# A change to a kernel

A Trainium2 kernel in raw Bass. Each change is traced through the code before it is run; then its result is given, and at the end why.

## The inputs

From the reference program:

~~~python
D_MODEL = 1024
BATCH = 1
SEQ = 512
DEPTH = 2
DEC_BATCH = 1
DEC_SEQ = 64
PAST_LEN = 512
CHUNK = 64
N_A_LAYERS = DEPTH // 2
N_B_LAYERS = DEPTH - N_A_LAYERS
M_HEADS = 8
M_DV = D_MODEL // M_HEADS
M_DK = M_DV // 2
M_IN = 2 * M_HEADS * M_DK + 2 * D_MODEL + 2 * M_HEADS
A_HEADS = 8
A_DH = D_MODEL // (2 * A_HEADS)
N_BUCKETS = 32
MAX_DISTANCE = 128
Q_BLOCK = 128
D_FF = -(-8 * D_MODEL // (3 * 256)) * 256
EPS = 1e-6
NEG_BIG = -1e30
kernel_name = 'yoco_mlstm_diffattn_stream_step'
_drawn_inputs = setup_inputs
def setup_inputs(seed: int = 0) -> dict:
    key = jax.random.key(seed)
    ks = jax.random.split(key, 40)
    def nrm(k, shape, scale):
        return jax.random.normal(k, shape, jnp.float32) * scale
    def gain(k, shape):
        return 1.0 + nrm(k, shape, 0.02)
    fan = D_MODEL ** -0.5
    b_in = nrm(ks[12], (N_A_LAYERS, M_HEADS), 0.1)
    b_f = jnp.linspace(3.0, 6.0, M_HEADS, dtype=jnp.float32)[None, :] + nrm(ks[13], (N_A_LAYERS, M_HEADS), 0.1)
    return {
        'x_prompt': nrm(ks[0], (BATCH, SEQ, D_MODEL), 1.0),
        'x_sample': nrm(ks[1], (DEC_BATCH, DEC_SEQ, D_MODEL), 1.0),
        'c_prompt': nrm(ks[2], (BATCH, D_MODEL), 1.0),
        'c_sample': nrm(ks[3], (DEC_BATCH, D_MODEL), 1.0),
        'state_mlstm_C': nrm(ks[4], (N_A_LAYERS, DEC_BATCH, M_HEADS, M_DK, M_DV), 0.1),
        'state_mlstm_n': nrm(ks[5], (N_A_LAYERS, DEC_BATCH, M_HEADS, M_DK), 0.1),
        'state_mlstm_m': jax.random.uniform(ks[6], (N_A_LAYERS, DEC_BATCH, M_HEADS), jnp.float32, 0.0, 2.0),
        'cache_k': nrm(ks[7], (DEC_BATCH, PAST_LEN, A_HEADS, 2, A_DH), 1.0),
        'cache_v': nrm(ks[8], (DEC_BATCH, PAST_LEN, A_HEADS, 2 * A_DH), 1.0),
        'ada_w': nrm(ks[9], (DEPTH, D_MODEL, 6 * D_MODEL), 0.5 * fan),
        'ada_b': nrm(ks[10], (DEPTH, 6 * D_MODEL), 0.02),
        'norm_g': gain(ks[11], (DEPTH, 2, D_MODEL)),
        'mlstm_w_in': nrm(ks[14], (N_A_LAYERS, D_MODEL, M_IN), fan),
        'mlstm_b_gates': jnp.concatenate([b_in, b_f], axis=-1),
        'mlstm_head_g': gain(ks[15], (N_A_LAYERS, M_HEADS, M_DV)),
        'mlstm_w_out': nrm(ks[16], (N_A_LAYERS, D_MODEL, D_MODEL), fan),
        'kv_norm_g': gain(ks[17], (D_MODEL,)),
        'w_k': nrm(ks[18], (D_MODEL, D_MODEL), fan),
        'w_v': nrm(ks[19], (D_MODEL, D_MODEL), fan),
        'k_norm_g': gain(ks[20], (A_DH,)),
        'attn_w_q': nrm(ks[21], (N_B_LAYERS, D_MODEL, D_MODEL), fan),
        'q_norm_g': gain(ks[22], (N_B_LAYERS, A_DH)),
        'attn_lambda': nrm(ks[23], (N_B_LAYERS, 4, A_DH), 0.1),
        'attn_head_g': gain(ks[24], (N_B_LAYERS, 2 * A_DH)),
        'attn_w_o': nrm(ks[25], (N_B_LAYERS, D_MODEL, D_MODEL), fan),
        'rel_bias': nrm(ks[26], (N_BUCKETS, A_HEADS), 0.5),
        'ffn_w_gate': nrm(ks[27], (DEPTH, D_MODEL, D_FF), fan),
        'ffn_w_up': nrm(ks[28], (DEPTH, D_MODEL, D_FF), fan),
        'ffn_w_down': nrm(ks[29], (DEPTH, D_FF, D_MODEL), D_FF ** -0.5),
    }
def setup_inputs(seed=0):
    import zlib
    import numpy as np
    out = dict(_drawn_inputs(seed))
    spreads = {}
    factors = {'mlstm_head_g': 8.0,
     'kv_norm_g': 2.85,
     'k_norm_g': 2.943,
     'q_norm_g': 8.0,
     'attn_head_g': 99.202,
     'cache_v': 35.438}
    for name, (base, spread) in spreads.items():
        noise = np.random.default_rng([zlib.crc32(name.encode()), seed]).standard_normal(out[name].shape)
        drawn = base * np.exp(spread * noise) if base else spread * noise
        out[name] = __import__('jax').numpy.asarray(drawn.astype(out[name].dtype))
    for name, factor in factors.items():
        out[name] = (out[name] * factor).astype(out[name].dtype)
    return out
~~~

## The kernel

This version passes the check below. Parts that the changes do not touch are left out, as marked.

~~~python
import math
from contextlib import ExitStack
import numpy as np
import concourse.bass as bass
from concourse import mybir
F32 = mybir.dt.float32
F32R = mybir.dt.float32r
ALU = mybir.AluOpType
ACT = mybir.ActivationFunctionType
AX = mybir.AxisListType
P = 128
D = 1024
KT = D // P
TP, TS = 512, 64
T = TP + TS
HT = T // 2
# ... lines 17 to 23 left out
FH = FT // 2
# ... lines 25 to 30 left out
U_GATES, U_Q, U_K, U_V, U_O, U_OUT = 0, 1, 5, 9, 17, 25
U_FFN0 = 33
FFN_HALF = 2 * FH + KT
U_AK = U_FFN0 + 2 * FFN_HALF
U_AQ0, U_AV, U_AQ, U_AO = U_AK + 8, U_AK + 10, U_AK + 16, U_AK + 24
U_FFN1 = U_AK + 32
def down_units():
    return [f + hf * FFN_HALF + 2 * FH for f in (U_FFN0, U_FFN1) for hf in range(2)]
def is_down(u):
    return any(d <= u < d + KT for d in down_units())
def stream_index(u):
    d = sum(1 for v in range(u) if is_down(v))
    if is_down(u):
        return d
# ... lines 45 to 51 stand in the diff
NSMALL = S_ADAB + 192
A_IN, A_HN, A_FFN0, A_KV, A_Q, A_O, A_FFN1 = range(7)
BUF = [0, 1, 0, 1, 0, 0, 1]
SHIFT = [0, 0, 1, 0, 1, 0, 1]
N_IN, N_FFN0, N_KV, N_FFN1 = range(4)
GATE_A, SH_B, GATE_B, LAYER = 2, 3, 5, 6
# ... lines 58 to 64 left out
        self.eng, self.sem, self.n, self.turns = eng, sem, 0, 0
# ... lines 66 to 68 left out
    def wait(self, but=0):
        self.eng.wait_ge(self.sem, self.turns + (self.n - but))
def loop(eng, count, body, steps=None, per_turn=0):
    if count == 1:
        body(0)
        return
    start = steps.n if steps else 0
    with eng.Fori(0, count) as i:
        if steps:
            steps.turns = i * per_turn
        body(i)
# ... lines 80 to 86 stand in the diff
        psum = ctx.enter_context(nc.psum_tensor("psum", [P, 8, 512], F32))
        base = -(-nc.sbuf_base // 32) * 32
        top = [base]
        def at(name, shape, offset, dt=F32):
            return nc.alloc_sbuf_tensor_at(name, shape, dt, offset=offset)
        def new(name, shape, dt=F32):
            off = top[0]
            top[0] += -(-int(np.prod(shape[1:])) * 4 // 32) * 32
            return at(name, shape, off, dt)
# ... lines 96 to 98 left out
        buf_at = [top[0], top[0] + 2 * half_act]
# ... lines 100 to 106 left out
        ada_ring = new("ada_ring", [P, 2, KT, P])
        cst = new("cst", [P, NCONST])
        sml = new("sml", [P, NSMALL])
        mod = new("mod", [P, 12 * KT, 2])
        gain = new("gain", [P, 4, KT, 2])
        rstd = new("rstd", [P, T])
        tmp = new("tmp", [P, 6, T])
# ... lines 114 to 117 left out
        tiny = new("tiny", [P, 200])
        slab = ctx.enter_context(nc.sbuf_tensor("slab", [P, (top[0] - base) // 4], F32))
        del slab
        act = [[at(f"act{b}_{part}", [P, KT, TW], buf_at[b] + i * half_act, F32R)
                for i, part in enumerate(("hi", "lo"))] for b in range(2)]
        ada_first = at("ada_first", [P, 6, 2, KT, P], arena)
        xr = at("xr", [P, KT, T], buf_at[1])
        oh_sb = at("oh_sb", [32, LINE], buf_at[1] + half_act)
        tab_sb = at("tab_sb", [32, H], buf_at[1] + half_act + LINE * 4)
        off = buf_at[1] + half_act + LINE * 4 + 32
# ... lines 128 to 134 stand in the diff
        vm = at("vm", [P, TT, H, 130], off + (8 * T + TT * H * DK) * 4)
        assert (8 * T + TT * H * (DK + 130)) * 4 <= 2 * FH * T * 4
        long_rows = at("long_rows", [H, 4, T], buf_at[1])
        qw = at("qw", [P, 4, TW], buf_at[1] + 4 * TW * 4)
        dec = at("dec", [P, H, TW], buf_at[1] + half_act)
# ... lines 140 to 143 left out
        mix_hi = at("mix_hi", [P, 4, MK, HT], buf_at[0], F32R)
        mix_lo = at("mix_lo", [P, 2, MK, HT], buf_at[0] + 4 * MK * HT * 4, F32R)
# ... lines 146 to 186 left out
        mean_sq = cst[:, C_MEAN:C_MEAN + 1].broadcast_to([P, P])
        LAMC, VEC = tiny[:, 0:1], tiny[:, 1:2]
        halves = lambda bank, lo=0, n=HT: psum[:, bank:bank + 2, lo:lo + n]
        as2 = lambda ap: ap.rearrange("p (a b) -> p a b", a=2)
        def head_part(part, h, c0=0, c1=T):
            return (early_hi, early_lo)[part][h][:, c0:c1] if h < 4 else act[BUF[A_O]][part][:, h, c0:c1]
        cond_ready, params_ready, line_in = sem("cond_ready"), sem("params_ready"), sem("line_in")
        x_in_sem = [sem(f"x_in{c}") for c in range(4)]
        mod_first = sem("mod_first")
        line_stored, line_done, line_mm = sem("line_stored"), sem("line_done"), sem("line_mm")
        line_back, line_spread = sem("line_back"), sem("line_spread")
        ada_first_in = [sem(f"ada_first_in{g}") for g in range(ADA_START // 2)]
# ... lines 199 to 205 stand in the diff
        evac = [sem(f"evac{s}") for s in range(2)]
        v_tail = sem("v_tail")
        sq_ready, acc_done, ms_ready, ms_read, y0_ready, rstd_ready = (
# ... lines 209 to 249 left out
        def product_used(eng, hf, g):
# ... lines 251 to 253 left out
            else:
                eng.wait_ge(unit_done, U_FFN1 + hf * FFN_HALF + 2 * FH + 2 * n + 2)
        def ring_free(eng, hf, g):
            if g >= 4:
                product_used(eng, hf, g - 4)
            else:
                eng.wait_ge(unit_done, U_FFN1 + hf * FFN_HALF + 2 * FH - (g < 2))
# ... lines 261 to 263 left out
        row = lambda r, c0=0, c1=T: (short_rows if r < R_A else long_rows)[:, r % 4, c0:c1]
        acol = tiny[:, 8:48].rearrange("p (t h) -> p t h", h=H)
        wnew = tiny[:, 48:88].rearrange("p (t h) -> p t h", h=H)
        ssq, den5, z5, y5, t5, f5 = (tiny[:, c:c + TT] for c in (88, 93, 98, 103, 108, 113))
# ... lines 268 to 275 left out
        rcol = tiny[:, 120:125]
        zcol, ycol, tcol = tiny[:, 125:130], tiny[:, 130:135], tiny[:, 135:140]
        mx, nmx, den, rec = (tiny[:, c:c + 6].rearrange("p (g c) -> p g c", c=2) for c in (140, 146, 152, 158))
        lam4 = tiny[:, 164:168]
        EPSC = tiny[:, 170:171]
        qgs, ahg = tiny[:, 168:169], tiny[:, 169:170]
# ... lines 282 to 290 stand in the diff
            if u0 // 2 > 0:
                eng.wait_ge(evac[u0 % 2], i + u0 // 2)
        def separate(eng):
            eng.sem_inc(waited, 1)
        @block.sync
        def _(sp):
            def load_unit(u0, i=0):
                src, blocks = (w_down, FH) if is_down(u0) else (w_stream, KT)
                if u0 >= 2:
                    sp.wait_ge(lo_split, i * 2 + (u0 - 1))
                sp.dma_start(raw[:, u0 % 2, 0:blocks * P], src[i * 2 + stream_index(u0)]).then_inc(raw_in[u0 % 2], 16)
            def load_ada(n0, i=0):
                p = (n0 - ADA_START) // 2
# ... lines 304 to 316 stand in the diff
                        load_unit(u0 + j, i)
                        if ada0 is not None:
                            load_ada(ada0 + j, i)
                loop(sp, pairs, pair)
            sp.dma_start(cs_in, cond).then_inc(cond_ready, 16)
            sp.dma_start(oh_sb[:, :], oh_line).then_inc(line_in, 16)
            sp.dma_start(tab_sb[:, :], table).then_inc(line_in, 16)
            for c in range(4):
                sp.dma_start(x[:, 2 * c:2 * c + 2, :], x_in[:, 2 * c:2 * c + 2, :]).then_inc(x_in_sem[c], 16)
            for c0, c1 in ((C_ID, C_MEAN + 1), (C_BLK, C_HEAD), (C_OHC, NCONST)):
                sp.dma_start(cst[:, c0:c1], consts[:, c0:c1]).then_inc(params_ready, 16)
            sp.dma_start(sml[:, :], small).then_inc(params_ready, 16)
            for g in range(KT):
# ... lines 330 to 334 left out
                sp.dma_start(ada_first[:, g % 6].rearrange("p u k c -> p u (k c)"),
                             ada_w[g:g + KT + 1:KT].rearrange("u p n -> p u n")).then_inc(ada_first_in[g], 16)
# ... lines 337 to 341 left out
            for a in range(2):
                if a == 0:
                    sp.wait_ge(c_zero, 1)
                sp.dma_start(c0n[a * DK:(a + 1) * DK, :, a, :], c0n_in[:, a::2, :]).then_inc(c0n_loaded, 16)
            for u in (3, 4):
                load_unit(u)
            load_pairs(5, 2, 18)
            def load_rows(h):
# ... lines 350 to 354 left out
                sp.dma_start(dec[:, h, 0:T], line_dram[h, 1:2, 0:T].broadcast_to([P, T])).then_inc(rows_in[h // 4], 16)
                sp.dma_start(qw[a * DK:(a + 1) * DK, p, P:T], line_dram[h, 2:3, P:T].broadcast_to([DK, T - P])).then_inc(rows_in[h // 4], 16)
            for h in range(H):
                load_unit(U_V + h)
# ... lines 359 to 371 stand in the diff
                if step % 2 == 0:
                    if h == 0:
# ... lines 374 to 377 left out
                    sp.dma_start(line_rep[:, :], line_dram[h, 0:1, :].broadcast_to([P, LINE])).then_inc(line_back, 16)
                else:
                    sp.wait_ge(line_back, 16 * (h + 1))
# ... lines 381 to 392 stand in the diff
            def load_head(h):
                s = h % 2
                if h == 0:
                    sp.wait_ge(ada_mv, 16)
                    sp.wait_ge(unit_done, U_AK)
                    sp.wait_ge(line_spread, 16 * H)
                elif h == 1:
                    sp.wait_ge(unit_done, U_AQ + 2)
                else:
                    sp.wait_ge(av_done, 5 * (h - 1))
                sp.dma_start(bias_p[s][:, :], bass.AP(line_dram.tensor, h * P * LINE + 191, [[LINE - 1, P], [1, 512]])).then_inc(stream_in[s], 16)
                for c in range(2):
                    sp.dma_start(bias_s[c * TS:(c + 1) * TS, s],
                                 bass.AP(line_dram.tensor, h * P * LINE + 63, [[LINE - 1, TS], [1, T]])).then_inc(stream_in[s], 16)
                sp.dma_start(kc_sb[s][:, :], kcache[h]).then_inc(stream_in[s], 16)
                sp.dma_start(vc_sb[s][:, :, :].rearrange("p k e -> p (k e)"), vcache[h]).then_inc(stream_in[s], 16)
# ... lines 409 to 412 left out
            def load_out(n):
# ... lines 414 to 416 left out
                sp.dma_start(raw[:, u % 2, 0:KT * P].rearrange("p (u n) -> p u n", u=2),
                             w_stream[m:m + 2, :, c:c + 512].rearrange("u p n -> p u n")).then_inc(raw_in[u % 2], 16)
# ... lines 419 to 446 left out
        def _(pool):
            steps = Steps(pool, pool_step)
            def split_unit(u0, i=0, parts=None, used=None, pieces=1):
# ... lines 450 to 455 left out
                elif u0 >= 2 and parts is None:
                    pool.wait_ge(unit_done, i * 2 + (u0 - 1))
# ... lines 458 to 541 left out
        def _(pe):
            mm = pe.matmul
            def project(u0, i, parts, nk=KT, shift=0, ready=None, bank=None, k0=0, k1=None, weights=None, free=None):
                s = u0 % 2
                weights = weights or w_parts[s]
                b = 2 * s if bank is None else bank
                if k0 == 0:
                    pe.wait_ge(lo_split, i * 2 + (u0 + 1))
                    if free:
                        free()
                    else:
                        wait_evac(pe, u0, i)
                for k in range(k0, nk if k1 is None else k1):
                    if ready:
                        pe.wait_ge(ready[0], ready[1] + k)
                    for n, (wp, ap) in enumerate(SPLIT3):
                        for half in range(2):
                            n_cols = HT + 2 * (half and shift)
                            last = mm(psum[:, b + half, 0:n_cols], weights[wp][:, k, :],
                                      parts[ap][:, k, half * HT:half * HT + n_cols],
                                      start=(k == 0 and n == 0), stop=(k == nk - 1 and n == 2))
                if k1 is None:
                    last.then_inc(unit_done, 1)
            def matvec(rows, w, done):
                for k in range(KT):
                    for j in range(4):
                        r = slice(32 * j, 32 * j + 32)
                        last = mm(by_unit(rows[r]), cs_col(k), w(k)[:, :, r], start=(k == 0), stop=(k == KT - 1))
                last.then_inc(done, 1)
            def modulate(p):
# ... lines 572 to 581 stand in the diff
                    for kp in range(4):
                        u = u0 + 4 * nh + kp
                        s = u % 2
# ... lines 585 to 601 left out
                        last.then_inc(unit_done, 1)
# ... lines 603 to 716 left out
            for h in range(H):
# ... lines 718 to 728 left out
                if h == 1:
                    pe.wait_ge(mod_ready, 1)
# ... lines 731 to 739 left out
            pe.wait_ge(mod_ready, 2)
# ... lines 741 to 754 left out
            def out_pair(hf, n):
# ... lines 756 to 801 left out
                last_tile(0, 1, b0).then_inc(unit_done, 2)
            def ffn_last():
                for hf in range(2):
                    f = U_FFN1 + hf * FFN_HALF
                    feed, ready = act[BUF[A_FFN1]], (lo_ready[A_FFN1], 2)
                    if hf == 0:
                        project(f, 0, feed, shift=1, ready=ready, bank=4, free=lambda: pe.wait_ge(o_x, 5), k1=KT - 2)
# ... lines 809 to 813 left out
                        project(f + 1, 0, feed, shift=1, k0=4)
                    else:
                        project(f, 0, feed, shift=1)
                        project(f + 1, 0, feed, shift=1)
                    def hidden_pair(i):
                        project(f + 2, i, act[BUF[A_FFN1]], shift=1)
                        project(f + 3, i, act[BUF[A_FFN1]], shift=1)
                    loop(pe, FH - 1, hidden_pair)
                    for n in range(KT // 2):
                        out_pair(hf, n)
            def ffn(u0, a, norm, hid0):
                for hf in range(2):
                    f = u0 + hf * FFN_HALF
                    project(f, 0, act[BUF[a]], shift=1, ready=(lo_ready[a], 2) if hf == 0 else None)
                    if hf == 0:
# ... lines 829 to 846 stand in the diff
                    loop(pe, KT // 2 - 1, down_pair)
            ffn(U_FFN0, A_FFN0, N_FFN0, 0)
# ... lines 849 to 887 left out
            pe.wait_ge(mod_ready, 4)
# ... lines 889 to 917 left out
            def query_part(n, i0, i1):
# ... lines 919 to 935 left out
                elif i1 == 48:
                    last.then_inc(unit_done, 1)
# ... lines 938 to 997 left out
            def out_part(f):
# ... lines 999 to 1013 left out
                if c == 3:
                    last.then_inc(unit_done, 1)
# ... lines 1016 to 1025 left out
            parts = iter(range(16))
# ... lines 1027 to 1072 left out
            last.then_inc(unit_done, 1)
            for n, banks in ((5, 4), (6, 4), (7, 0)):
                pe.wait_ge(lo_split, U_AO + n + 1)
                for j in range(2):
# ... lines 1077 to 1080 left out
                    last.then_inc(unit_done if j else o_done, 1)
            ffn_last()
        @block.scalar
        def _(sa):
# ... lines 1085 to 1098 left out
            def shift_hi(a, c):
                af(act[BUF[a]][0][:, :, T:TW], mod[:, c * KT:(c + 1) * KT, :], ACT.Copy).then_inc(hi_ready[a], 1)
# ... lines 1101 to 1110 left out
            for tile, k0, k1 in ((cs_tiles[0], 0, 4), (cs_tiles[1], 4, 7), (cs_tiles[2], 7, 8)):
                af(tile[:, :, 0:2], cs_in[:, k0:k1, :], ACT.Silu).then_inc(silu_ready, 1)
# ... lines 1113 to 1126 left out
            sa.wait_ge(unit_done, 1)
            af(as2(row(R_IG)), psum[0:H, 0:2, 0:HT], ACT.Identity, bias=sml[0:H, S_BG:S_BG + 1])
            af(as2(row(R_F)), psum[32:32 + H, 0:2, 0:HT], ACT.Identity,
               bias=sml[32:32 + H, S_BG:S_BG + 1]).then_inc(evac[0], 1)
# ... lines 1131 to 1135 left out
            for m in range(8):
                u = U_Q + m
                sa.wait_ge(unit_done, u + 1)
# ... lines 1139 to 1149 left out
            def mixer_values(nh):
                sa.wait_ge(unit_done, U_V + 4 * nh + 4)
# ... lines 1152 to 1192 left out
            for h in range(H + 1):
# ... lines 1194 to 1204 left out
                if h < H:
                    u = U_O + h
                    sa.wait_ge(unit_done, u + 1)
# ... lines 1208 to 1231 left out
            def hidden(c0, u0):
                def tile(i, first=False):
                    sa.wait_ge(evac[1], i + (u0 // 2 + 1))
                    if not first:
                        sa.wait_ge(hf_ready, i + c0)
                    for g, a0, a1 in grp:
                        last = af(tmp[:, 4, a0:a1], tmp[:, 2, a0:a1], ACT.Silu, bias=shift_sb[:, 0, g:g + 1])
                    last.then_inc(sg_ready, 1)
                    sa.wait_ge(hf_ready, i + (c0 + 1))
                    separate(sa)
                    af(hid[0][:, i, :], tmp[:, 5, :], ACT.Copy).then_inc(hhi_ready, 1)
                tile(0, first=c0 == 0)
                loop(sa, FH - 1, lambda i: tile(i + 1))
# ... lines 1245 to 1254 left out
            def hidden_mixed(hf):
                c0, u0 = FH * (2 + hf), U_FFN1 + hf * FFN_HALF
                def tile(i, odd, between=(), first=False):
                    if first:
                        sa.wait_ge(first_gate, 1)
                    else:
                        sa.wait_ge(evac[1], i + (u0 // 2 + 1))
                    sa.wait_ge(hf_ready, i + c0)
                    for g, a0, a1 in grp:
                        last = af(tmp[:, 4, a0:a1], tmp[:, 2, a0:a1], ACT.Silu, bias=shift_sb[:, 0, g:g + 1])
                    last.then_inc(sg_ready, 1)
                    for g in between:
                        ring_part(hf, g)
                    sa.wait_ge(hf_ready, i + (c0 + 1))
                    separate(sa)
                    af(hid[0][:, i, :], tmp[:, 5 if odd else 1, :], ACT.Copy).then_inc(hhi_ready, 1)
                def two_tiles(i, between=()):
                    tile(i * 2 + 1, True)
                    for m, row_ in enumerate((0, 1)):
                        sa.wait_ge(mix_sum, i * 3 + (3 * MK * hf + 1 + 2 * m))
                        af(mix_hi[:, 2 * m:2 * m + 2, i, :], as2(tmp[:, row_, :]), ACT.Copy).then_inc(mix_hi_ready, 1)
                    tile(i * 2 + 2, False, between)
                tile(0, False, first=hf == 0)
                loop(sa, MK - 1, two_tiles)
                two_tiles(MK - 1, (0, 1, 2))
# ... lines 1280 to 1290 left out
                        ring_part(hf, g + 4)
            sa.wait_ge(mod_ready, 2)
# ... lines 1293 to 1298 stand in the diff
            sa.wait_ge(mod_ready, 4)
            shift_hi(A_Q, LAYER)
            feed(U_FFN0 + FFN_HALF + 2 * FH, N_KV, [(A_KV, kv_gain), (A_Q, gain_of(2))])
# ... lines 1302 to 1323 left out
            def att_values_out(nh):
                sa.wait_ge(unit_done, U_AV + 4 * nh + 4)
# ... lines 1326 to 1382 left out
            def z_prompt(h):
                af(tmp[:, 1, 0:TP], psum[:, 6, :], ACT.Identity, bias=EPSC, scale=D / P).then_inc(oz_ready, 1)
# ... lines 1385 to 1389 left out
            def head_hi(h):
# ... lines 1391 to 1394 left out
                elif h == 4:
                    sa.wait_ge(unit_done, U_AO)
# ... lines 1397 to 1443 left out
            sa.wait_ge(unit_done, U_FFN1 + FFN_HALF)
# ... lines 1445 to 1455 left out
        def _(ve):
# ... lines 1457 to 1460 left out
            def set_gain(n, c):
                return stt(out=gain[:, n], in0=mod[:, 8 * c:8 * c + 8, :], scalar=1.0,
                           in1=sml[:, S_NG + 16 * n:S_NG + 16 * n + 16].rearrange("p (m g) -> p m g", g=2),
                           op0=ALU.add, op1=ALU.mult)
            def modulation(n0, n1, done, norm=None):
                p, units = (n0 - ADA_START) // 2, n1 - n0
                cols = rstd[:, 0:32 * units]
                ve.wait_ge(ada_mv, p + units // 2)
                steps(ve.transpose(cols, pair_rows(p, units // 2)))
                steps.wait()
                last = tt_(mod[:, n0:n1, :], by_unit(cols)[:, :, 0:2],
                           sml[:, S_ADAB + 2 * n0:S_ADAB + 2 * n1].rearrange("p (m g) -> p m g", g=2), ALU.add)
                if norm:
                    steps(last)
                    steps.wait()
# ... lines 1476 to 1488 stand in the diff
                steps(stt(out=t, in0=t, scalar=-0.5, in1=z, op0=ALU.mult, op1=ALU.mult))
                steps.wait()
# ... lines 1491 to 1509 left out
            def shift_lo(a, c):
                ve.wait_ge(hi_ready[a], 1)
                tt_(act[BUF[a]][1][:, :, T:TW], mod[:, 8 * c:8 * c + 8, :], act[BUF[a]][0][:, :, T:TW].bitcast(F32),
                    ALU.subtract).then_inc(lo_ready[a], 1)
            def scaled_lo(a, scale, m0, i=0):
                m = i * 2 + m0
                ve.wait_ge(hi_ready[a], i * 2 + (m0 + 1 + SHIFT[a]))
                for g, c0, c1 in grp:
                    last = stt(out=act[BUF[a]][1][:, m, c0:c1], in0=x[:, m, c0:c1], scalar=scale(m, g),
                               in1=act[BUF[a]][0][:, m, c0:c1].bitcast(F32), op0=ALU.mult, op1=ALU.subtract)
                last.then_inc(lo_ready[a], 1)
# ... lines 1521 to 1527 stand in the diff
                        ve.wait_ge(unit_done, i * 2 + (u0 + j + 1))
                        for half, a0, a1, g in parts3:
                            xs = x[:, m, half * HT + a0:half * HT + a1]
                            last = stt(out=xs, in0=psum[:, 2 * s + half, a0:a1], scalar=mod[:, i * 2 + (8 * c + j), g:g + 1],
                                       in1=xs, op0=ALU.mult, op1=ALU.add)
                        last.then_inc(evac[s], 1)
                        if feeds:
                            ve.wait_ge(evac[s], i + ((u0 + j) // 2 + 1))
                        for a, scale in feeds:
# ... lines 1537 to 1550 stand in the diff
                    ve.tensor_copy(shift_sb[:, 1, :], psum[:, 1, HT:HT + 2])
                    tt_(as2(tmp[:, 3, :]), halves(0), as2(rstd[:, :]), ALU.mult).then_inc(evac[0], 1)
                    ve.wait_ge(evac[0], i + ((u0 + 1) // 2 + 1))
                    ve.wait_ge(sg_ready, i + (c0 + 1))
                    for g, a0, a1 in grp:
                        last = stt(out=tmp[:, 5, a0:a1], in0=tmp[:, 3, a0:a1], scalar=shift_sb[:, 1, g:g + 1],
                                   in1=tmp[:, 4, a0:a1], op0=ALU.add, op1=ALU.mult)
                    last.then_inc(hf_ready, 1)
# ... lines 1559 to 1575 stand in the diff
            acc_clear()
            for half in range(2):
                ve.wait_ge(line_mm, half + 1)
# ... lines 1579 to 1584 left out
            def first_modulation(m):
# ... lines 1586 to 1588 left out
                steps(tt_(mod[:, m:m + KT + 1:KT, :], by_unit(first_cols[m % 2])[:, :, 0:2],
                          sml[:, S_ADAB:S_ADAB + 4 * KT].rearrange("p (a m g) -> p a m g", a=2, g=2)[:, :, m, :], ALU.add))
# ... lines 1591 to 1631 left out
            def mixer_values(nh):
                ve.wait_ge(unit_done, U_V + 4 * nh + 4)
# ... lines 1634 to 1664 left out
            def weigh_keys(tt):
                n = P if tt < 4 else TS
                ve.wait_ge(ktr_ready, tt + 1)
                tt_(kw[0:n, tt], psum[0:n, 6, :].rearrange("p (h d) -> p h d", h=H),
                    wnew[0:n, tt].unsqueeze(2).broadcast_to([n, H, DK]), ALU.mult).then_inc(kw_ready, 1)
# ... lines 1670 to 1761 left out
            modulation(32, 40, 2, norm=(1, SH_B + 1))
            shift_lo(A_FFN0, SH_B)
# ... lines 1764 to 1777 stand in the diff
            shift_lo(A_Q, LAYER)
            acc_clear(2)
            residual(U_FFN0 + FFN_HALF + 2 * FH, GATE_B, N_KV, [(A_KV, kv_gain), (A_Q, gain_of(2))])
            def kq_raw(c, u):
                s = u % 2
                ve.wait_ge(unit_done, u + 1)
# ... lines 1784 to 1845 left out
            for nh in range(2):
                ve.wait_ge(unit_done, U_AV + 4 * nh + 4)
# ... lines 1848 to 1857 left out
            def query_second(n):
                u = U_AQ + n
                ve.wait_ge(unit_done, u + 1)
# ... lines 1861 to 1893 left out
            def part_to_x(f):
                n, c = divmod(f, 4)
                m, half = 2 * OUT_PARTS[n][0] + c // 2, c % 2
                if c == 3:
                    ve.wait_ge(unit_done, U_AO + n + 1)
# ... lines 1899 to 1906 left out
            def out_residual():
                for m in range(KT + 1):
                    if m < KT:
                        if m % 2 == 0:
                            ve.wait_ge(o_done, m // 2 + 1)
                        else:
                            ve.wait_ge(unit_done, U_AO + 5 + m // 2)
# ... lines 1914 to 1919 left out
                        if m >= 6:
                            ve.wait_ge(o_x, m + 1)
                            ve.sem_inc(evac[m - 6], 4 + (m == 7))
# ... lines 1923 to 1969 left out
            def hidden_mixed(hf):
                c0, u0 = FH * (2 + hf), U_FFN1 + hf * FFN_HALF
                even, odd = as2(tmp[:, 1, :]), as2(tmp[:, 5, :])
                def tile(i, is_odd, gate_parts=(), up_parts=(), sums=None, first=False):
                    h, bank = tmp[:, 5 if is_odd else 1, :], 4 if first else 2
                    ve.wait_ge(unit_done, i * 2 + (u0 + 1))
                    ve.wait_ge(sg_ready, i + c0)
                    ve.tensor_copy(shift_sb[:, 0, :], psum[:, bank + 1, HT:HT + 2])
                    tt_(as2(tmp[:, 2, :]), halves(bank), as2(rstd[:, :]), ALU.mult).then_inc(first_gate if first else evac[1], 1)
                    for g in gate_parts:
                        ring_rest(hf, g)
                    ve.wait_ge(unit_done, i * 2 + (u0 + 2))
                    ve.wait_ge(hid_ready, i + c0)
                    ve.tensor_copy(shift_sb[:, 1, :], psum[:, 1, HT:HT + 2])
                    tt_(as2(tmp[:, 3, :]), halves(0), as2(rstd[:, :]), ALU.mult).then_inc(evac[0], 1)
                    ve.wait_ge(evac[0], i + ((u0 + 1) // 2 + 1))
                    ve.wait_ge(sg_ready, i + (c0 + 1))
                    for g, a0, a1 in grp:
                        last = stt(out=h[:, a0:a1], in0=tmp[:, 3, a0:a1], scalar=shift_sb[:, 1, g:g + 1],
                                   in1=tmp[:, 4, a0:a1], op0=ALU.add, op1=ALU.mult)
                    last.then_inc(hf_ready, 1)
                    ve.wait_ge(hf_ready, i + (c0 + 1))
                    if sums:
                        sums()
                    for g in up_parts:
                        ring_rest(hf, g)
                    ve.wait_ge(hhi_ready, i + (c0 + 1))
                    tt_(hid[1][:, i, :], h, hid[0][:, i, :].bitcast(F32), ALU.subtract).then_inc(hid_ready, 1)
                def two_tiles(i, gate_parts=(), up_parts=()):
                    done = lambda n: i * 2 + (2 * MK * hf + n)
                    summed = lambda n: i * 3 + (3 * MK * hf + n)
                    def first_sums():
                        mix = as2(tmp[:, 0, :])
                        tt_(mix[:, 0], even[:, 1], even[:, 0], ALU.subtract)
                        tt_(mix[:, 1], odd[:, 1], even[:, 1], ALU.subtract).then_inc(mix_sum, 1)
                    tile(i * 2 + 1, True, sums=first_sums)
                    ve.wait_ge(mix_sum, summed(1))
                    tt_(even[:, 1], as2(tmp[:, 0, :])[:, 1], even[:, 0], ALU.add).then_inc(mix_sum, 1)
                    ve.wait_ge(mix_sum, summed(2))
                    tt_(even[:, 0], odd[:, 0], even[:, 1], ALU.subtract).then_inc(mix_sum, 1)
                    ve.wait_ge(mix_hi_ready, done(1))
                    tt_(mix_lo[:, 0:2, i, :], as2(tmp[:, 0, :]), mix_hi[:, 0:2, i, :].bitcast(F32), ALU.subtract).then_inc(mix_lo_ready, 1)
                    ve.wait_ge(mix_hi_ready, done(2))
                    tt_(hid_both[:, :, i * 2, HT:T], even, mix_hi[:, 2:4, i, :].bitcast(F32), ALU.subtract).then_inc(mix_lo_ready, 1)
                    ve.wait_ge(mix_lo_ready, done(2))
                    tile(i * 2 + 2, False, gate_parts, up_parts)
# ... lines 2016 to 2019 left out
            def residual_pairs(hf):
                d0 = U_FFN1 + hf * FFN_HALF + 2 * FH
                first, own, third = (tmp[:, r, c * HT:(c + 1) * HT] for r, c in ((0, 0), (0, 1), (1, 0)))
# ... lines 2023 to 2037 left out
                for g in range(7 * (KT // 2)):
# ... lines 2039 to 2043 left out
                    if j == 2:
# ... lines 2045 to 2052 left out
                        ve.sem_inc(evac[(d0 + m) % 2], 1)
                    elif j == 3:
                        if n > 0:
                            ve.wait_ge(evac[(d0 + m - 1) % 2], (d0 + m - 1) // 2 + 1)
                        tt_(own, b0, first, ALU.add).then_inc(block_read, 1)
# ... lines 2058 to 2068 left out
                    elif j == 6:
# ... lines 2070 to 2072 left out
                        ve.sem_inc(evac[(d0 + m + 1) % 2], 1)
# ... lines 2074 to 2078 left out
def _buckets():
# ... lines 2080 to 2082 left out
    large = exact + (np.log(np.maximum(n, 1).astype(np.float32) / np.float32(exact)) / np.float32(math.log(far / exact))
                     * np.float32(nb - exact)).astype(np.int32)
    return np.where(rel > 0, nb, 0) + np.where(n < exact, n, np.minimum(large, nb - 1))
def _constants():
    c = np.zeros((P, NCONST), np.float32)
    c[:, C_ID:C_ID + P] = np.eye(P)
    c[:, C_MEAN:C_MEAN + P] = 1.0 / D
    c[:, C_BLK:C_BLK + P] = np.kron(np.eye(2), np.ones((64, 64))) / 64
    c[:, C_HEAD:C_HEAD + P] = 1.0 / P
    c[:, C_OHC:C_OHC + 64] = np.eye(8).reshape(1, 64)
    c[:, C_CAUSAL:C_CAUSAL + P] = np.where(np.arange(P)[:, None] > np.arange(P)[None, :], NEG, 0.0)
    c[:, C_SEL2:C_SEL2 + 64] = np.tile(np.eye(64), (2, 1))
    c[:, C_ONE:] = 1.0
    line = (np.arange(32)[:, None] == _buckets()[None, :]).astype(np.float32)
    return c, line
def _by_tile(w):
    k, m = w.shape[0] // P, w.shape[1] // P
# ... lines 2100 to 2105 stand in the diff
    s = np.zeros((P, NSMALL), np.float32)
    s[:, S_NG:S_NG + 64] = np.repeat(_columns(i["norm_g"].reshape(-1)), 2, axis=1)
    s[:, S_KVG:S_KVG + 16] = np.repeat(_columns(i["kv_norm_g"]), 2, axis=1)
    s[:, S_MHG:S_MHG + 8] = i["mlstm_head_g"][0].T
    s[:, S_KG] = np.tile(i["k_norm_g"], 2)
    s[:, S_QG] = np.tile(i["q_norm_g"][0], 2)
# ... lines 2112 to 2115 left out
    s[:, S_LAM:S_LAM + 256] = i["attn_lambda"][0].reshape(1, 256)
    s[:, S_ADAB:] = np.repeat(_columns(i["ada_b"].reshape(-1)), 2, axis=1)
    return s
def _arrays(i):
    w_in = i["mlstm_w_in"][0]
    gates = np.zeros((D, P), np.float32)
    gates[:, 0:8] = w_in[:, 3072:3080]
    gates[:, 32:40] = w_in[:, 3080:3088]
    stream = [_by_tile(gates), _by_tile(w_in[:, 0:1024]), _by_rows(w_in[:, 1024:2048]), _by_tile(w_in[:, 2048:3072]),
              _by_tile(i["mlstm_w_out"][0])]
    down = []
    for l in range(2):
        gate, up = _by_tile(i["ffn_w_gate"][l]), _by_tile(i["ffn_w_up"][l])
        stream.append(np.stack([gate, up], axis=1).reshape(2 * FT, P, D))
        if l == 0:
            stream += [_by_tile(i["w_k"]), _by_rows(i["w_v"]), _by_tile(i["attn_w_q"][0]), _by_tile(i["attn_w_o"][0])]
        for hf in range(2):
            down.append(_by_tile(i["ffn_w_down"][l][hf * FH * P:(hf + 1) * FH * P]))
    consts, line = _constants()
    x = np.concatenate([i["x_prompt"][0], i["x_sample"][0]], axis=0)
# ... lines 2136 to 2148 stand in the diff
    }
_OUTS = {"y": (P, KT, T), "cp": (DK, H * 129), "cs": (DK, H * 129), "m": (H, TS + 1), "k": (P, H, T), "vp": (P, 4, D), "vs": (TS, D)}
def kernel(**inputs):
# ... lines 2152 to 2154 left out
    arrays = {f"in_{n}": np.ascontiguousarray(a) for n, a in _arrays({n: np.asarray(a) for n, a in inputs.items()}).items()}
    ins = [nc.dram_tensor(n, a.shape, mybir.dt.from_np(a.dtype), kind="ExternalInput").ap() for n, a in arrays.items()]
    line = nc.dram_tensor("line", (H, P, LINE), F32, kind="Internal").ap()
    outs = [nc.dram_tensor(f"out_{n}", s, F32, kind="ExternalOutput").ap() for n, s in _OUTS.items()]
    build(nc, *ins, line, *outs)
    r = run_bass_kernel_spmd(nc, [arrays], core_ids=[0]).results[0]
    y, cp, cs, m, k, vp, vs = (np.asarray(r[f"out_{n}"]) for n in _OUTS)
    y = y.transpose(2, 1, 0).reshape(T, D)
    k = k.transpose(2, 1, 0).reshape(T, H, 2, 64)
    vp = vp.transpose(1, 0, 2).reshape(TP, H, P)
# ... lines 2165 to 2169 left out
~~~

## The check

Each version is built for the chip and then run in the instruction-level simulator with its race detector on. The run must end, and the outputs must be finite and agree with the reference within bounds. A version can fail by a data race, a semaphore race, a deadlock, NaN or inf, wrong values, a read of memory that it has not written, or a refusal by the build. The simulator fills memory that was never written with NaN and refuses most reads of bytes that still belong to an earlier tile. The race detector takes semaphore waits and drains, with what follows from them, as order. Queue order serves between TensorE's matmuls and transposes, except in the row-tile case below; on another engine it does not order a compute instruction's write after an earlier compute instruction's read, whatever the distance. It also counts as data races, when nothing orders them, two engines on one PSUM bank and 32-partition quadrant, reads included; two matmuls from different row tiles of one tiling mode into one bank and quadrant; and two Pool instructions in which different Q7 cores both read or both write the same 16 partitions, the cores being counted from each operand's start partition. A wait on an engine's compute instruction covers its earlier compute instructions. Most reads of SBUF or PSUM bytes last written under another tensor's name are refused, padding included.

## Change 1, to the kernel above

~~~diff
--- before.py
+++ after.py
@@ -45,7 +45,7 @@
     moved = 8 if U_AQ0 <= u < U_AV else -2 if U_AV <= u < U_AQ + 2 else 0
     return u - d + moved
 ADA_START = 16
-ADA_QUADS = 48
+ADA_ROWS = 48
 C_ID, C_MEAN, C_BLK, C_HEAD, C_OHC, C_CAUSAL, C_SEL2, C_ONE = 0, 128, 256, 384, 512, 576, 704, 768
 NCONST = 776
 S_NG, S_KVG, S_MHG, S_KG, S_QG, S_AHG, S_BG, S_M0, S_LAM, S_ADAB = 0, 64, 80, 88, 89, 90, 91, 92, 93, 349
@@ -80,7 +80,7 @@
     if steps:
         assert steps.n - start == per_turn, (steps.n - start, per_turn)
         steps.n, steps.turns = start + per_turn * count, 0
-def build(nc, x_in, cond, consts, small, oh_line, table, w_stream, w_down, ada_w, c0n_in, kcache, vcache,
+def build(nc, x_in, cond, cond_rows, consts, small, oh_line, table, w_stream, w_down, ada_w, c0n_in, kcache, vcache,
           line_dram, y_out, cp_out, cs_out, m_out, k_out, vp_out, vs_out):
     with ExitStack() as ctx:
         sem = lambda name: ctx.enter_context(nc.semaphore(name))
@@ -128,7 +128,8 @@
         w_q1 = [at(f"w_q1_{part}", [P, KT, P], off + n * KT * P * 4, F32R) for n, part in enumerate(("hi", "lo"))]
         line_sb = at("line_sb", [H, LINE], off + 2 * KT * P * 4)
         assert 2 * LINE * 4 + 32 + 2 * KT * P * 4 <= half_act
-        ada_quad = at("ada_quad", [P, 4, KT, P], buf_at[1])
+        cond_sb = at("cond_sb", [P, 2 * D], buf_at[1])
+        prod_sb = at("prod_sb", [P, 2, D], buf_at[1] + 2 * D * 4)
         off = arena
         qk = at("qk", [P, 8, T], off)
         kw = at("kw", [P, TT, H, DK], off + 8 * T * 4)
@@ -199,7 +200,9 @@
         ada_in = [sem(f"ada_in{s}") for s in range(2)]
         first_mv, xm_ready, cs_zero, ada_mv = (sem(n) for n in ("first_mv", "xm_ready", "cs_zero", "ada_mv"))
         silu_ready, mod_ready = sem("silu_ready"), sem("mod_ready")
-        quad_in, quad_mv, quad_free, quad_mod = (sem(n) for n in ("quad_in", "quad_mv", "quad_free", "quad_mod"))
+        cond_rows_in, silu_rows_ready = sem("cond_rows_in"), sem("silu_rows_ready")
+        row_in = [sem(f"row_in{s}") for s in range(2)]
+        row_used, row_mod = sem("row_used"), sem("row_mod")
         raw_in = [sem(f"raw_in{s}") for s in range(2)]
         hi_split, lo_split = sem("hi_split"), sem("lo_split")
         unit_done = sem("unit_done")
@@ -282,9 +285,9 @@
         shift_sb = tiny[:, 172:176].rearrange("p (s g) -> p s g", g=2)
         first_rows = lambda g: psum[:, 4 + g % 4, 0:64]
         pair_rows = lambda p, n=1: psum[:, 5, 64 * (p % 8):64 * (p % 8) + 64 * n]
-        quad_rows = psum[:, 4, 0:4 * 32]
+        silu_rows = [psum[:, 4 + 2 * g:6 + 2 * g, :].rearrange("p b n -> p (b n)") for g in range(2)]
+        dots = tiny[:, 176:180]
         first_cols = [tmp[:, 5, 64 * c:64 * c + 64] for c in (1, 2)]
-        quad_cols = tmp[:, 0, 0:4 * 32]
         by_unit = lambda ap: ap.rearrange("p (u c) -> p u c", c=32)
         block = ctx.enter_context(nc.Block())
         def wait_evac(eng, u0, i=0):
@@ -304,13 +307,13 @@
                 if p >= 1:
                     sp.wait_ge(ada_mv, i + p)
                 sp.dma_start(ada_ring[:, n0 % 2].rearrange("p k c -> p (k c)"), ada_w[i * 2 + n0]).then_inc(ada_in[n0 % 2], 16)
-            def load_quad(q, parts):
-                if q == 0:
-                    sp.wait_ge(unit_done, U_OUT + 8)
-                else:
-                    sp.wait_ge(quad_mv, q)
-                for j in parts:
-                    sp.dma_start(ada_quad[:, j].rearrange("p k c -> p (k c)"), ada_w[ADA_QUADS + 4 * q + j]).then_inc(quad_in, 16)
+            def load_row_pair(p0, i=0):
+                for j in range(2):
+                    if p0 == 0:
+                        sp.wait_ge(ada_mv, 16)
+                    else:
+                        sp.wait_ge(row_used, i * 2 + (2 * p0 - 1 + j))
+                    sp.dma_start(ada_ring[:, j].rearrange("p k c -> p (k c)"), ada_w[i * 2 + (ADA_ROWS + 2 * p0 + j)]).then_inc(row_in[j], 16)
             def load_pairs(u0, pairs, ada0=None):
                 def pair(i):
                     for j in range(2):
@@ -359,13 +362,16 @@
                 load_ada(22 + h)
                 load_rows(h)
             load_pairs(U_O, 9, 30)
-            def load_four(u0, q):
-                for j in range(4):
-                    load_unit(u0 + j)
-                    if j >= 1:
-                        load_quad(q, (j - 1,) if j < 3 else (2, 3))
-            for n in range((FH - 1) // 2):
-                load_four(U_FFN0 + 2 + 4 * n, n)
+            def load_tile(u0, p0, i=0):
+                load_unit(u0, i)
+                load_unit(u0 + 1, i)
+                load_row_pair(p0, i)
+            load_unit(U_FFN0 + 2)
+            load_unit(U_FFN0 + 3)
+            sp.wait_ge(unit_done, U_OUT + 8)
+            sp.dma_start(cond_sb[:, :], cond_rows.broadcast_to([P, 2 * D])).then_inc(cond_rows_in, 16)
+            load_row_pair(0)
+            loop(sp, FH - 2, lambda i: load_tile(U_FFN0 + 4, 1, i))
             sp.wait_ge(state_stored, 128)
             def spread_line(step):
                 h = step // 2
@@ -381,12 +387,11 @@
                     sp.dma_start(line_dram[h], line_rep[:, :]).then_inc(line_spread, 16)
             for u in range(55, 63):
                 load_unit(u)
-                if u in (56, 59):
-                    load_quad(5 if u == 56 else 6, range(4))
                 spread_line(u - 55)
+                if u % 2 == 0:
+                    load_row_pair(10 + (u - 56) // 2)
             load_pairs(63, 1)
-            for n in range((FH - 1) // 2):
-                load_four(65 + 4 * n, 7 + n)
+            loop(sp, FH - 1, lambda i: load_tile(65, 14, i))
             for u in range(85, 93):
                 load_unit(u)
                 spread_line(8 + u - 85)
@@ -572,10 +577,6 @@
                 for half in range(2):
                     pe.wait_ge(ada_in[half], 16 * (p + 1))
                 matvec(pair_rows(p), lambda k: ada_ring[:, :, k, :], ada_mv)
-            def modulate_four(q, i=0):
-                pe.wait_ge(quad_in, i * 64 + 64 * (q + 1))
-                pe.wait_ge(quad_free, i + (q + 1))
-                matvec(quad_rows, lambda k: ada_quad[:, :, k, :], quad_mv)
             def project_values(u0, a, tails, ada0=None, between=None, free=None, banks=(range(TT), range(TT))):
                 parts = act[BUF[a]]
                 for nh in range(2):
@@ -829,18 +830,13 @@
                         pe.wait_ge(vn_ready, H)
                         norm_sums(norm)
                     project(f + 1, 0, act[BUF[a]], shift=1)
-                    if hf == 1:
-                        modulate_four(6)
-                    def hidden_four(i):
-                        for j in range(4):
-                            project(f + 2 + j, i * 2, act[BUF[a]], shift=1)
-                        modulate_four(7 * hf, i)
-                    loop(pe, (FH - 1) // 2, hidden_four)
+                    def hidden_pair(i):
+                        project(f + 2, i, act[BUF[a]], shift=1)
+                        project(f + 3, i, act[BUF[a]], shift=1)
+                    loop(pe, FH - 1, hidden_pair)
                     d = f + 2 * FH
                     project(d, 0, hid, nk=FH, ready=(hid_ready, hid0 + FH * hf + 1))
                     project(d + 1, 0, hid, nk=FH)
-                    if hf == 0:
-                        modulate_four(5)
                     def down_pair(i):
                         project(d + 2, i, hid, nk=FH)
                         project(d + 3, i, hid, nk=FH)
@@ -1293,6 +1289,11 @@
             shift_hi(A_FFN0, SH_B)
             feed(U_OUT, N_FFN0, [(A_FFN0, gain_of(1))])
             norm_guess(N_FFN0)
+            sa.wait_ge(cond_rows_in, 16)
+            sa.wait_ge(mod_ready, 3)
+            for b in range(4):
+                last = af(psum[:, 4 + b, :], cond_sb[:, 512 * b:512 * b + 512], ACT.Silu)
+            last.then_inc(silu_rows_ready, 1)
             hidden(0, U_FFN0)
             sa.wait_ge(unit_done, U_FFN0 + FFN_HALF)
             hidden(FH, U_FFN0 + FFN_HALF)
@@ -1476,13 +1477,22 @@
                     last = set_gain(*norm)
                 last.then_inc(mod_ready, 1)
                 ve.wait_ge(mod_ready, done)
-            def modulation_four(q, i=0):
-                ve.wait_ge(quad_mv, i + (q + 1))
-                ve.transpose(quad_cols, quad_rows).then_inc(quad_free, 1)
-                ve.wait_ge(quad_free, i + (q + 2))
-                n0 = ADA_QUADS + 4 * q
-                tt_(mod[:, bass.ds(i * 4 + n0, 4), :], by_unit(quad_cols)[:, :, 0:2],
-                    sml[:, bass.ds(i * 8 + (S_ADAB + 2 * n0), 8)].rearrange("p (m g) -> p m g", g=2), ALU.add).then_inc(quad_mod, 1)
+            def modulation_rows(p0, i=0):
+                if p0 == 0:
+                    ve.wait_ge(silu_rows_ready, 1)
+                else:
+                    ve.wait_ge(row_mod, i + p0)
+                for j in range(2):
+                    ve.wait_ge(row_in[j], i * 16 + 16 * (p0 + 1))
+                    w = ada_ring[:, j].rearrange("p k c -> p (k c)")
+                    for g in range(2):
+                        last = ve.tensor_tensor_reduce(w if g else prod_sb[:, j, :], w, silu_rows[g], 1.0, 0.0, ALU.mult, ALU.add,
+                                                       dots[:, 2 * j + g:2 * j + g + 1])
+                    last.then_inc(row_used, 1)
+                ve.wait_ge(row_used, i * 2 + (2 * p0 + 2))
+                n0 = ADA_ROWS + 2 * p0
+                tt_(mod[:, bass.ds(i * 2 + n0, 2), :], dots.rearrange("p (m g) -> p m g", g=2),
+                    sml[:, bass.ds(i * 4 + (S_ADAB + 2 * n0), 4)].rearrange("p (m g) -> p m g", g=2), ALU.add).then_inc(row_mod, 1)
             def newton(y, z, t, out):
                 steps(tt_(t, y, y, ALU.mult))
                 steps.wait()
@@ -1521,7 +1531,7 @@
             gain_of = lambda n: (lambda m, g: gain[:, n, m, g:g + 1])
             kv_gains = sml[:, S_KVG:S_KVG + 16].rearrange("p (m g) -> p m g", g=2)
             kv_gain = lambda m, g: kv_gains[:, m, g:g + 1]
-            def residual(u0, c, norm=None, feeds=()):
+            def residual(u0, c, norm=None, feeds=(), rows=None):
                 def pair(i):
                     for j in range(2):
                         s, m = (u0 + j) % 2, i * 2 + j
@@ -1537,14 +1547,18 @@
                             scaled_lo(a, scale, j, i)
                         if norm is not None:
                             acc_tile(norm, j, i)
+                    if rows is not None:
+                        modulation_rows(rows, i)
                 loop(ve, KT // 2, pair)
-            def hidden(c0, u0, q0=None):
-                def tile(i, first=False):
+            def hidden(c0, u0, rows):
+                def tile(i, first=False, between=None):
                     ve.wait_ge(unit_done, i * 2 + (u0 + 1))
                     if not first:
                         ve.wait_ge(sg_ready, i + c0)
                     ve.tensor_copy(shift_sb[:, 0, :], psum[:, 3, HT:HT + 2])
                     tt_(as2(tmp[:, 2, :]), halves(2), as2(rstd[:, :]), ALU.mult).then_inc(evac[1], 1)
+                    if between:
+                        between()
                     ve.wait_ge(unit_done, i * 2 + (u0 + 2))
                     if not first:
                         ve.wait_ge(hid_ready, i + c0)
@@ -1559,17 +1573,12 @@
                     ve.wait_ge(hf_ready, i + (c0 + 1))
                     ve.wait_ge(hhi_ready, i + (c0 + 1))
                     tt_(hid[1][:, i, :], tmp[:, 5, :], hid[0][:, i, :].bitcast(F32), ALU.subtract).then_inc(hid_ready, 1)
-                def two_tiles(i):
-                    tile(i * 2 + 1)
-                    tile(i * 2 + 2)
-                    modulation_four(q0, i)
                 tile(0, first=c0 == 0)
-                if q0 is None:
-                    loop(ve, FH - 1, lambda i: tile(i + 1))
+                if rows == 0:
+                    tile(1, between=lambda: modulation_rows(0))
+                    loop(ve, FH - 2, lambda i: tile(i + 2, between=lambda: modulation_rows(1, i)))
                 else:
-                    if q0 > 0:
-                        modulation_four(q0 - 1)
-                    loop(ve, (FH - 1) // 2, two_tiles)
+                    loop(ve, FH - 1, lambda i: tile(i + 1, between=lambda: modulation_rows(rows, i)))
             steps(ve.memset(tiny[:, :], 0.0))
             steps.wait()
             steps(ve.memset(EPSC, EPS))
@@ -1764,14 +1773,12 @@
             acc_clear(1)
             residual(U_OUT, GATE_A, N_FFN0, [(A_FFN0, gain_of(1))])
             modulation(40, 48, 3)
-            ve.sem_inc(quad_free, 1)
             ve.wait_ge(state_stored, 128)
             norm_rstd(N_FFN0)
-            hidden(0, U_FFN0, q0=0)
-            residual(U_FFN0 + 2 * FH, GATE_B)
-            modulation_four(5)
-            hidden(FH, U_FFN0 + FFN_HALF, q0=7)
-            ve.wait_ge(quad_mod, 12)
+            hidden(0, U_FFN0, 0)
+            residual(U_FFN0 + 2 * FH, GATE_B, rows=10)
+            hidden(FH, U_FFN0 + FFN_HALF, 14)
+            ve.wait_ge(row_mod, 24)
             set_gain(3, LAYER + SH_B + 1)
             set_gain(2, LAYER + 1).then_inc(mod_ready, 1)
             ve.wait_ge(mod_ready, 4)
@@ -2100,6 +2107,8 @@
     return w.reshape(k, P, m, P).transpose(2, 1, 0, 3).reshape(m, P, k * P)
 def _by_rows(w):
     return w.reshape(4, 2, P, 2, 512).transpose(3, 0, 2, 1, 4).reshape(8, P, 1024)
+def _by_output(w):
+    return w.T.reshape(-1, P, w.shape[0])
 def _columns(v):
     return v.reshape(-1, P).T
 def _small(i):
@@ -2136,13 +2145,14 @@
     return {
         "x": x.T.reshape(KT, P, T).transpose(1, 0, 2),
         "cond": np.stack([_columns(i["c_prompt"][0]), _columns(i["c_sample"][0])], axis=2),
+        "cond_rows": np.concatenate([i["c_prompt"], i["c_sample"]], axis=1),
         "consts": consts,
         "small": _small(i),
         "oh_line": line,
         "table": i["rel_bias"],
         "w_stream": np.concatenate(stream),
         "w_down": np.concatenate(down),
-        "ada_w": np.concatenate([_by_tile(i["ada_w"][l]) for l in range(2)]),
+        "ada_w": np.concatenate([_by_tile(i["ada_w"][0]), _by_output(i["ada_w"][1])]),
         "c0n": np.concatenate([i["state_mlstm_C"][0, 0], i["state_mlstm_n"][0, 0][:, :, None]], axis=2).transpose(1, 0, 2),
         "kcache": i["cache_k"][0].transpose(1, 2, 3, 0).reshape(H, P, PAST),
         "vcache": i["cache_v"][0].reshape(4, P, H, P).transpose(2, 1, 0, 3).reshape(H, P, 4 * P),
~~~

### Trace

1. Hunks in order.
- `ADA_QUADS` becomes `ADA_ROWS`, still 48.
- `build` gains the input `cond_rows`.
- `ada_quad` (16 KiB at `buf_at[1]`) becomes `cond_sb` (8 KiB) plus `prod_sb` (8 KiB) at the same place.
- The quad semaphores go. `cond_rows_in`, `silu_rows_ready`, `row_in[2]`, `row_used` and `row_mod` come.
- `silu_rows` takes PSUM banks 4-5 and 6-7, and `dots` takes `tiny[:,176:180]`.
- Sync: `load_row_pair` refills `ada_ring`, and the FFN0 load order is rewritten.
- PE: `modulate_four` goes and the hidden loop runs in pairs.
- Scalar: four Silu writes into banks 4-7.
- Vector: `modulation_rows` is called from `hidden` and `residual`, followed by a wait on `row_mod` 24.
- Host: layer-1 `ada_w` is transposed by output, and `cond_rows` is added.

2. Counts. D_FF is 2816, so there are 22 tiles and FH = 11. In `hidden(0)`, `modulation_rows(0)` sits in tile 1, and 9 loop trips cover pairs 1 to 9. `residual` adds pairs 10 to 13 and `hidden(FH)` adds 14 to 23. That is 24 pairs covering mod units 48 to 95, so `ve.wait_ge(row_mod, 24)` is met. Sync loads pair 0, then 1-9 in the loop, 10-13 after units 56, 58, 60 and 62, then 14-23. The sets agree.

3. Are all weight units still loaded? `load_pairs(U_O, 9, 30)` ends at unit 34. Units 35 and 36 are explicit, the 9 trips from 37 reach 54, then come 55-62, 63-64, and 10 trips from 65 reach 84. None is missing. On PE, `hidden_pair` over 10 trips covers f+2 to f+21, as required.

4. Ring refill. Pair p, slot j waits `row_used >= 2p-1+j`. For p=1, j=0 the value 1 marks the use of pair 0's slot 0; j=1 needs 2. At p=5 the values are 9 and 10. At p=23 they are 45 and 46. Each is exactly the use of that slot by the previous pair. `row_in[j]` is waited at 16(p+1), with only one DMA in flight per semaphore, so the full 16 means landed data. Pair 0 waits `ada_mv` 16, after PE's last read of the ring.

5. Can the queues deadlock? After units 37 and 38, sync waits `row_used` 1 and 2. Vector supplies these in tile 1 after unit 35 (`unit_done` 36), which is already loaded. Pair 0 and the condition rows are loaded before that. At u=58, pair 11 waits `row_used` 22, supplied by residual trip 0 after units 55 and 56. Pair 14 waits 28, supplied by trip 3 after 61 and 62, both loaded. Pair 23 waits 46, supplied by tile 9 of the second half after its gate unit 81, loaded as well. No cycle appears. Scalar waits `mod_ready` 3 before its Silu writes; vector raises it before `norm_rstd`, with no dependence on the Silu rows.

6. Memory at `buf_at[1]`. The condition DMA follows `unit_done >= U_OUT + 8` = 33, so PE has finished reading act[1]. A_FFN0 is in act[0]. A_KV overwrites act[1] only after `mod_ready` 4, which follows `row_mod` 24. Scalar's reads of `cond_sb` precede `silu_rows_ready`, on which vector waits, so that chain covers them too.

7. PSUM. The first FFN's projections use banks 0-3. Bank 5's modulation use is ended by `mod_ready` 3. Do `norm_sums`, `norm_guess` or `norm_rstd` for N_FFN0 still read banks 4-7 unordered with the Silu writes? Their bodies are left out, so this remains open and carries no weight. PSUM fp32 writes by Scalar are legal, and the two-bank vector read resembles `halves`. Each product has one PSUM and one SBUF tensor input, within the Trainium skill's PSUM page limit of one PSUM tensor input per VectorE instruction.

8. Values. `_by_output` gives 48 blocks [128, 1024] whose row p holds the weights of output n*128+p. The rows of c are prompt then sample, so `dots[2j+g]` matches `mod[:, n0+j, g]`. The bias slice starts at S_ADAB + 2*n0 and advances by 4 per trip, two columns per unit. The values agree with the old layout.

9. `dots` reuse: pair p's products wait `row_mod` p, so the earlier add has read the four columns. The add itself waits `row_used` 2p+2, which covers all four accumulator outputs. `prod_sb[:, j]` is rewritten only in the next pair, after that same wait. These close.

10. Now the two products inside one j. The line is `ve.tensor_tensor_reduce(w if g else prod_sb[:, j, :], w, silu_rows[g], ...)`. At j=0, g=0 reads `w` = `ada_ring[:, 0]` and writes `prod_sb[:, 0]`. At g=1 the instruction reads `w` and writes its 1024 products back over `w`. Is the write at g=1 ordered after the read at g=0? `row_in[0]` is waited before both. `last.then_inc(row_used, 1)` sits after both, and nothing on vector waits until both j are issued. So there is neither a wait nor a drain between the read and the overwrite.

11. Does queue order or the pipeline flush supply that order? The check states that queue order on an engine other than TensorE does not order a write after an earlier read, whatever the distance. The Trainium skill's VectorE page describes the DRAIN as a start gap and not a visibility fence. Even if the silicon would stream this pair safely, the detector takes only semaphore waits and drains. The same-element overlap within g=1 alone is in place and harmless; the conflict is with g=0, over all 4 KiB per partition of `w`. The surrounding code fits this rule: `first_sums` reads `even[:, 1]`, and `ve.wait_ge(mix_sum, summed(1))` stands before `even[:, 1]` is overwritten.

12. Could another access cover it? The refill DMA waits on `row_used`, which orders later traffic only. The pattern repeats for both j and all 24 pairs, first met at pair 0 in tile 1 of the first FFN half.

13. Weighing: counts, loads, slots, waits and host layout close. The norm's PSUM use is unseen. The unordered overwrite of `w` by g=1 after its read by g=0 exists on every schedule and is met at the first pair. Values would probably be right, but the forecast is that the race detector reports a data race on `ada_ring`.

Verdict before the run: it fails with a data race (chance of passing: 12 in 100).

### Result

The version passed the check.

## Why change 1 passed

A near version failed with a data race:

~~~text
RaceCondition: Single-core race (core 0)
WRITE(prod_sb_78) without proper synchronization with prior op WRITE(prod_sb_78) which is DVE instruction #372, but this WRITE is only synchronized with DVE instructions through #368.
Prior Instruction I-11233 : DVE TENSOR_TENSOR_REDUCE wait:S[row_in0]>=16 out=[dt.float32@prod_sb_78_set:[[1024, 128], [1, 1024]], dt.float32@tiny_65_set+176:[[200, 128], [1, 1]]] in=[dt.float32@ada_ring_55_set:[[2048, 128], [1, 1024]], dt.float32@psum_set+2048:[[4096, 128], [1, 1024]], 0, 1] isa_opcode=174 verify=True op_name=TENSOR_TENSOR_REDUCE rd1_en=True subdim=0 shape=CustomDveShape.TTSS imm2=0.0 row=1 perf_max=0 stateful=False 
[cut]
~~~

From that version to this one:

~~~diff
--- before.py
+++ after.py
@@ -130,5 +130,5 @@
         assert 2 * LINE * 4 + 32 + 2 * KT * P * 4 <= half_act
         cond_sb = at("cond_sb", [P, 2 * D], buf_at[1])
-        prod_sb = at("prod_sb", [P, D], buf_at[1] + 2 * D * 4)
+        prod_sb = at("prod_sb", [P, 2, D], buf_at[1] + 2 * D * 4)
         off = arena
         qk = at("qk", [P, 8, T], off)
@@ -1481,9 +1481,11 @@
                 if p0 == 0:
                     ve.wait_ge(silu_rows_ready, 1)
+                else:
+                    ve.wait_ge(row_mod, i + p0)
                 for j in range(2):
                     ve.wait_ge(row_in[j], i * 16 + 16 * (p0 + 1))
                     w = ada_ring[:, j].rearrange("p k c -> p (k c)")
                     for g in range(2):
-                        last = ve.tensor_tensor_reduce(prod_sb[:, :], w, silu_rows[g], 1.0, 0.0, ALU.mult, ALU.add,
+                        last = ve.tensor_tensor_reduce(w if g else prod_sb[:, j, :], w, silu_rows[g], 1.0, 0.0, ALU.mult, ALU.add,
                                                        dots[:, 2 * j + g:2 * j + g + 1])
                     last.then_inc(row_used, 1)
~~~

The easiest break is the unused product output of four reductions per row pair. In the near version all four wrote `prod_sb[:, :]`. Its message names `DVE instruction #372`, which waits `S[row_in0]>=16`, reads `psum_set+2048` (bank 4, so g=0) and writes `tiny_65_set+176`: pair 0, j=0, g=0. The later WRITE is not named; it is likely j=0, g=1. No wait on a Vector completion stands between the two.

Now `w if g else prod_sb[:, j, :]` gives g=0 its own row per j, and g=1 writes over its own input. `prod_sb[:, j]` returns only in the next pair, after `ve.wait_ge(row_used, i * 2 + (2 * p0 + 2))`. The new `ve.wait_ge(row_mod, i + p0)` orders reuse of `dots` after the add that reads them. The refill waits on `row_used`, raised by g=1, and by the check's rule that covers g=0.

One pair stays without a wait: g=0 reads `w`, g=1 overwrites it. The message shows that write after write needs synchronization. The pass shows that this read-then-write was not reported. Likely g=1's own read of exactly the same `w` replaces g=0's as the read to be ordered. That is inferred from the pass; no printed rule states it.

On a chip. No chip run of this version is shown, and a pass in the simulator leaves that open.

The trace in hindsight. Steps 10 and 11 went wrong. Step 11 took "queue order on an engine other than TensorE does not order a write after an earlier read" and applied it to g=0's read of `w` against g=1's write. It assumed that the detector still holds g=0's read when g=1 itself reads the identical range and writes it in place. Step 11 dismissed that overlap as "in place and harmless" without asking whether it matters for the order. The cited `first_sums` case is different: the later overwrite of `even[:, 1]` does not read `even[:, 1]`. The choice `w if g else prod_sb[:, j, :]`, where only the instruction that reads `w` last writes it, was the printed hint.

Step 10 also says nothing on Vector waits until both j are issued; `ve.wait_ge(row_in[j], ...)` stands before j=1, though too late for the j=0 pair. Steps 4, 5 and 9 recount correctly. Step 9 closed `prod_sb` and `dots`, the real risks, but did not ask what one shared `prod_sb` would do within a pair.

To carry over. When back-to-back Vector reductions produce a full-size output that nobody reads, check that no two write the same scratch without a completion wait or an explicit drain between them. Treat an exact in-place overwrite by the last reader as a separate case from an overwrite by an instruction that does not read the range; this run accepted the former.
